# A change to a kernel

A Trainium2 kernel in Tile for eight cores. Each change is traced through the code before it is run; then its result is given, and at the end why.

## The inputs

From the reference program:

~~~python
D_MODEL = 2048
BATCH = 1
SEQ = 256
DEPTH = 1
HEAD_DIM = 128
N_HEADS_DIFF = 6
N_HEADS_MOBA = 4
N_HEADS_DIL = 6
N_SELF_HEADS = N_HEADS_DIFF + N_HEADS_MOBA + N_HEADS_DIL
W_DIFF = N_HEADS_DIFF * HEAD_DIM
W_MOBA = N_HEADS_MOBA * HEAD_DIM
W_DIL = N_HEADS_DIL * HEAD_DIM
MIX_WIDTH = W_DIFF + W_MOBA + W_DIL
DIFF_QK_DIM = HEAD_DIM // 2
Q_BLOCK = 128
MOBA_BLOCK = 256
MOBA_TOPK = 3
MOBA_Q_CHUNK = 64
DIL_PAIRS = ((128, 1), (512, 4), (2048, 16))
DIL_BLOCK = 128
N_BUCKETS = 32
REL_MAX_DIST = 2048
N_MEM = 256
N_MEM_HEADS = 4
MEM_WIDTH = N_MEM_HEADS * HEAD_DIM
D_FF = 5632
CONV_WIDTH = 3
NORM_EPS = 1e-6
NEG_INF = -1e30
kernel_name = 'hybrid_diff_moba_dilated_trunk'
_drawn_inputs = setup_float32
def setup_float32(seed: int = 0) -> dict:
    key = jax.random.key(0)
    ks = jax.random.split(key, 19)
    f32 = jnp.float32
    def w(k, shape, fan_in):
        return jax.random.normal(k, shape, f32) * fan_in ** -0.5
    def gain(k, shape):
        return 1.0 + 0.02 * jax.random.normal(k, shape, f32)
    return {
        'x': jax.random.normal(ks[0], (BATCH, SEQ, D_MODEL), f32),
        'mem': jax.random.normal(ks[1], (BATCH, N_MEM, D_MODEL), f32),
        'w_in': w(ks[2], (DEPTH, D_MODEL, 3 * MIX_WIDTH), D_MODEL),
        'w_out': w(ks[3], (DEPTH, MIX_WIDTH, D_MODEL), MIX_WIDTH),
        'g_mix': gain(ks[4], (DEPTH, D_MODEL)),
        'diff_lambda': 0.1 * jax.random.normal(ks[5], (DEPTH, 4, DIFF_QK_DIM), f32),
        'diff_subln': gain(ks[6], (DEPTH, HEAD_DIM)),
        'rel_bias_table': 0.3 * jax.random.normal(ks[7], (N_BUCKETS, N_SELF_HEADS), f32),
        'g_cross': gain(ks[8], (DEPTH, D_MODEL)),
        'g_mem': gain(ks[9], (DEPTH, D_MODEL)),
        'w_cq': w(ks[10], (DEPTH, D_MODEL, MEM_WIDTH), D_MODEL),
        'w_ckv': w(ks[11], (DEPTH, D_MODEL, 2 * MEM_WIDTH), D_MODEL),
        'w_co': w(ks[12], (DEPTH, MEM_WIDTH, D_MODEL), MEM_WIDTH),
        'g_ffn': gain(ks[13], (DEPTH, D_MODEL)),
        'w_up': w(ks[14], (DEPTH, D_MODEL, 2 * D_FF), D_MODEL),
        'conv_w': w(ks[15], (DEPTH, CONV_WIDTH, D_FF), CONV_WIDTH),
        'conv_b': 0.01 * jax.random.normal(ks[16], (DEPTH, D_FF), f32),
        'w_down': w(ks[17], (DEPTH, D_FF, D_MODEL), D_FF),
        'g_final': gain(ks[18], (D_MODEL,)),
    }
def setup_float32(seed=0):
    import zlib
    import numpy as np
    out = dict(_drawn_inputs(seed))
    spreads = {}
    factors = {'g_mix': 3.32,
     'diff_subln': 5.417,
     'g_cross': 8.0,
     'g_mem': 8.0,
     'g_ffn': 4.043,
     'conv_b': 28.277,
     'g_final': 8.083}
    for name, (base, spread) in spreads.items():
        noise = np.random.default_rng([zlib.crc32(name.encode()), seed]).standard_normal(out[name].shape)
        drawn = base * np.exp(spread * noise) if base else spread * noise
        out[name] = __import__('jax').numpy.asarray(drawn.astype(out[name].dtype))
    for name, factor in factors.items():
        out[name] = (out[name] * factor).astype(out[name].dtype)
    return out
def setup_inputs():
    return {k: jnp.asarray(v).astype(jnp.bfloat16) for k, v in setup_float32(0).items()}
~~~

## The kernel

This version passes the check below. Parts that the changes do not touch are left out, as marked.

~~~python
import math
import ml_dtypes
import numpy as np
import concourse.bass as bass
from concourse import mybir
F32 = mybir.dt.float32
BF16 = mybir.dt.bfloat16
F16 = mybir.dt.float16
F32R = mybir.dt.float32r
ALU = mybir.AluOpType
ACTF = mybir.ActivationFunctionType
AX = mybir.AxisListType
EPS = 1e-6
NEG = -1e30
ALL = ("core_a", "core_b", "hbm")
def input_shard_spec():
    return {
        "mem": (None, ALL, None),
        "w_out": (None, None, ALL),
        "w_cq": (None, None, ("core_a", "core_b")),
        "w_ckv": (None, None, ALL),
        "w_co": (None, None, ALL),
        "conv_w": (None, None, ALL),
        "conv_b": (None, ALL),
        "w_down": (None, ALL, None),
    }
def _bucket(d):
    if d < 16:
        return d
    r = np.float32(np.log(np.float32(d) / np.float32(16.0))) / np.float32(math.log(2048 / 16))
    return min(16 + int(np.float32(r * np.float32(16))), 31)
# ... lines 32 to 67 left out
FT = ((0, 128), (128, 128), (256, 64), (320, 128), (448, 128), (576, 128))
def kernel(tc, ins, outs):
    nc = tc.nc
    V, A, T = nc.vector, nc.scalar, nc.tensor
    RG = [list(range(8))]
# ... lines 73 to 77 left out
    bias_d = nc.dram_tensor("k_biasvec", [2, 384], F32)
# ... lines 79 to 83 left out
    NOSYNC = mybir.DependencyInfo(mybir.DependencyClass.NoSync, mybir.DependencyReason.DATA)
    SYNC = mybir.DependencyInfo(mybir.DependencyClass.Sync, mybir.DependencyReason.DATA)
    with ExitStack() as es:
        pool = es.enter_context(tc.sbuf_pool(name="sb", bufs=1))
        wk = es.enter_context(tc.sbuf_pool(name="wk", bufs=2))
        pp = es.enter_context(tc.psum_pool(name="pp", bufs=8))
        def ps(shape, dt=F32):
            return pp.tile(shape, dt, name="b", tag="b")
        ET = mybir.EngineType
# ... lines 93 to 96 left out
        def load(out, in_, depth=4, after=None):
            d = nc.sync.dma_start(out=out, in_=in_)
            if after is not None:
                tc.add_manual_dep(d.ins, after.ins.name, SYNC, reason="weight stream gate")
            if depth and len(stream) >= depth:
                tc.add_manual_dep(d.ins, stream[-depth].ins.name, SYNC, reason="weight stream window")
            stream.append(d)
            return d
        xr_, w_in = [], pool.tile([128, 16, 768], BF16, name="w_in", tag="wbig")
        for h in range(2):
            xr_.append(pool.tile([128, 2048], BF16, name=f"x_raw{h}", tag=f"xr{h}"))
        cb = pool.tile([128, 264], BF16, name="cb")
# ... lines 109 to 111 left out
        def load_win(k0, k1):
            for j in range(3):
                load(w_in[:, k0:k1, j * 256:(j + 1) * 256], wi[:, k0:k1, bass.ds(head_off[j], 256)], depth=9)
        nc.sync.dma_start(out=xr_[0][:, 0:1024], in_=xsrc[0:128, 0:1024])
        nc.sync.dma_start(out=cb[:], in_=cb_d[:, :])
        grow = pool.tile([16, 4, 128], BF16, name="grow")
        gsrc = [ins[n] if n == "g_final" else ins[n].rearrange("o d -> (o d)")
                for n in ("g_mix", "g_cross", "g_ffn", "g_final")]
        def load_gain(i, q):
            q.dma_start(out=grow[:, i, :], in_=gsrc[i].rearrange("(k p) -> k p", p=128))
        mem4 = wk.tile([128, 512], BF16, name="mem4", tag="ft0")
        cfb = wk.tile([128, 256], BF16, name="cfb", tag="fex")
        cf = pool.tile([128, 256], F32, name="cf")
        blk, grp = cf[:, 0:128], cf[:, 128:256]
        gmem = pool.tile([128, 16], BF16, name="gmem")
        lamr = wk.tile([128, 256], BF16, name="lamr", tag="fex")
        subg = pool.tile([128, 1], BF16, name="subg")
        w_ckv = pool.tile([128, 4, 512], BF16, name="w_ckv", tag="wck")
        wo_src = ins["w_out"].rearrange("o (k p) f -> p (o k) f", p=128)
        tab = pool.tile([32, 2], BF16, name="tab")
        bt = wk.tile([36, 384], BF16, name="bt", tag="ft0")
        flags = pool.tile([128, 8], F32, name="flags")
        cwr = pool.tile([4, 704], BF16, name="cwr")
# ... lines 135 to 147 left out
        m_all = pool.tile([128, 8, 512], F16, name="m_all")
        kv_all = pool.tile([128, 8, 256], F16, name="kv_all")
        o_all = [pool.tile([128, 8, 256], F16, name=f"o_all{h}") for h in range(2)]
        x1_my = [pool.tile([128, 8, 128], F16, name=f"x1_my{h}") for h in range(2)]
        oc_all = [pool.tile([128, 8, 64], BF16, name=f"oc_all{h}") for h in range(2)]
        x2_all = [pool.tile([128, 8, 256], F16, name=f"x2_all{h}") for h in range(2)]
        ss_all = [pool.tile([128, 8, 2], F32, name=f"ss_all{h}") for h in range(2)]
        s1_all = [pool.tile([64, 8, 2], F32, name=f"s1_all{h}") for h in range(2)]
        x2_my = [pool.tile([128, 8, 32], F16, name=f"x2_my{h}") for h in range(2)]
        RBW = ((1024, 1024), (1024, 768, 256))
        rb = [[pool.tile([128, w], BF16, name=f"rb{h}{i}") for i, w in enumerate(RBW[h])] for h in range(2)]
        shared = [m_all, kv_all, *o_all, *x1_my, *s1_all, *oc_all, *x2_all, *ss_all, *x2_my, *rb[0], *rb[1]]
        cc = es.enter_context(tc.collective(replica_groups=RG, shared_outs=[t[:] for t in shared], sems=len(shared) + 6))
        sem_of = {id(t): s for t, s in zip(shared, cc.sems)}
        def gather(dst, src, pat="R p f -> S p R f"):
            s = sem_of[id(dst)]
            inc = cc.remote_dma_broadcast_einops(dst[:], src, remote_sem=s, repeat=pat)
            cc.wait_inc(s, inc, acquire=[dst[:]])
        def alltoall(dst, src, pat="R p S f -> S p R f", sizes=None):
            s = sem_of[id(dst)]
            inc = cc.remote_dma_broadcast_einops(dst[:], src, remote_sem=s, rearrange=pat, sizes=sizes)
            cc.wait_inc(s, inc, acquire=[dst[:]])
        eps_t = pool.tile([128, 1], F32, name="eps_t")
        V.memset(eps_t[:], EPS)
        e128_t = pool.tile([128, 1], F32, name="e128_t")
        V.memset(e128_t[:], 128 * EPS)
        c16 = pool.tile([128, 1], BF16, name="c16")
        V.memset(c16[:], 1.0 / 16)
        c2k = pool.tile([128, 1], BF16, name="c2k")
        V.memset(c2k[:], 1.0 / 2048)
        ones_b = pool.tile([128, 128], BF16, name="ones_b")
        V.memset(ones_b[:], 1.0)
        ones_f = pool.tile([128, 128], F32, name="ones_f")
        V.memset(ones_f[:], 1.0)
        ones_r = pool.tile([128, 128], F32R, name="ones_r")
        V.tensor_copy(ones_r[:], ones_f[:])
        tabb = pool.tile([36, 2], BF16, name="tabb")
        V.memset(tabb[:], 1.0)
        cw = pool.tile([128, 6, 4], F32, name="cw")
        V.memset(cw[:], 0.0)
        gs = pool.tile([128, 6, 258], F16, name="gs")
        V.memset(gs[:, :, 0:2], 0.0)
        gcol = pool.tile([128, 64], F32, name="gcol")
        def gain_cols(i0, i1):
            gps = ps([128, 64], BF16)
            for i in range(i0, i1):
                T.transpose(gps[:, i * 16:(i + 1) * 16], grow[:, i, :], ident[0:16, 0:16])
            V.tensor_copy(gcol[:, i0 * 16:i1 * 16], gps[:, i0 * 16:i1 * 16])
        def rsqrt(out, in_, scale, bias, post=0.0):
            A.activation(out, in_, ACTF.Ln, bias=bias, scale=scale)
            A.activation(out, out, ACTF.Exp, bias=post, scale=-0.5)
        def rsqrt_v(out, in_, eps):
            rsqrt(out, in_, 1.0, (eps_t if eps == EPS else e128_t)[0:in_.shape[0]])
        xT = pool.tile([128, 16, 256], F16, name="xT", tag="xT")
        def x_transpose(h, i):
            tp = ps([128, 8, 128], BF16)
            for k in range(8):
                kk = i * 8 + k
                T.transpose(tp[:, k, :], xr_[h][:, kk * 128:(kk + 1) * 128], ident)
            def evac(a, b, act=False):
                if act:
                    for k in range(i * 8 + a, i * 8 + b):
                        A.activation(xT[:, k, h * 128:(h + 1) * 128], tp[:, k % 8, :], ACTF.Copy, scale=gcol[:, k:k + 1])
                    return
                V.tensor_tensor(xT[:, i * 8 + a:i * 8 + b, h * 128:(h + 1) * 128], tp[:, a:b, :],
                                gcol[:, i * 8 + a:i * 8 + b].unsqueeze(2).broadcast_to([128, b - a, 128]), ALU.mult)
            return evac
        xres = [None, None]
        def x_own(h):
            xo = wk.tile([128, 256], BF16, name="xo", tag="sqv")
            V.tensor_copy(xo[:], xr_[h][:, bass.ds(pid * 256, 256)])
            yield
            tp = ps([128, 2, 128], BF16)
            for c in range(2):
                T.transpose(tp[:, c, :], xo[:, c * 128:(c + 1) * 128], ident)
            xres[h] = pool.tile([128, 2, 128], BF16, name=f"xres{h}")
            V.tensor_copy(xres[h][:], tp[:])
            yield
        rs_x = [None, None]
        qsc = [None, None]
        def x_stat(h):
            s2 = pool.tile([128, 2], F32, name=f"xs2{h}")
            for i in range(2):
                junk = wk.tile([128, 1024], BF16, name="njunk", tag="mid2")
                A.activation(junk[:], xr_[h][:, i * 1024:(i + 1) * 1024], ACTF.Square,
                             scale=2048 ** -0.5, accum_out=s2[:, i:i + 1])
                yield
            ss = pool.tile([128, 1], F32, name=f"xss{h}")
            V.tensor_tensor(ss[:], s2[:, 0:1], s2[:, 1:2], ALU.add)
            rs = pool.tile([128, 1], F32, name=f"xrs{h}")
            rsqrt_v(rs[:], ss[:], EPS)
            rs_x[h] = rs
            bcd[h] = wk.tile([128, 128], F32, name="bcx")
# ... lines 241 to 244 left out
        def qkv(h, k0, k1):
            if k0 == 0:
                qk_ps[h] = ps([128, 4, 128])
                v_ps[h] = ps([128, 256])
            for k in range(k0, k1):
                st, sp = k == 0, k == 15
                xk = xT[:, k, h * 128:(h + 1) * 128]
                for m in range(4):
                    T.matmul(qk_ps[h][:, m, :], w_in[:, k, m * 128:(m + 1) * 128], xk, start=st and m == 0, stop=sp and m == 3)
                T.matmul(v_ps[h][:], xk, w_in[:, k, 512:768], start=st, stop=sp)
        def norm_mem():
            ss = pool.tile([128, 1], F32, name="mss")
            junk = wk.tile([128, 512], F32, name="njunk2", tag="mid2")
            A.activation(junk[:], mem4[:], ACTF.Square, accum_out=ss[:])
            mp = ps([128, 1])
            T.matmul(mp[:], blk, ss[:], start=True, stop=True)
            yield
            rs = pool.tile([128, 1], F32, name="mrs")
            rsqrt_v(rs[:], mp[:], EPS)
            hi = pool.tile([128, 1], BF16, name="mhi")
            V.tensor_copy(hi[:], rs[:])
            lo = pool.tile([128, 1], F32, name="mlo")
            V.tensor_tensor(lo[:], rs[:], hi[:], ALU.subtract)
            dg = wk.tile([128, 2, 128], BF16, name="dg")
            V.tensor_scalar(dg[:, 0, :], ident, rs[:], None, ALU.mult)
            V.tensor_scalar(dg[:, 1, :], ident, lo[:], None, ALU.mult)
            tp = ps([128, 4, 128])
            yield
# ... lines 273 to 277 left out
            ms = pool.tile([128, 512], F16, name="ms")
# ... lines 279 to 281 left out
            tc.add_manual_dep(mi.ins, ev["w_in"].ins.name, SYNC, reason="exchange after the weight loads")
            gather(m_all, ms[:])
            yield
        q_t = pool.tile([128, 2, 256], F32R, name="q_t")
        km = pool.tile([128, 2, 2, 256], F32R, name="km")
        v_t = pool.tile([128, 2, 256], F16, name="v_t")
        rbx = {}
        def x_bcast(h):
            rp = ps([128, 128])
            T.matmul(rp[:], ones_f[:], bcd[h][:], start=True, stop=True)
            fl = ps([128, 1])
            T.matmul(fl[:], flip_f[:], rs_x[h][:], start=True, stop=True)
            q = pool.tile([128, 1], F32, name=f"qsc{h}")
            V.tensor_scalar(q[:], fl[:], flags[:, 0:1], None, ALU.mult)
            qsc[h] = q
            rbx[h] = wk.tile([128, 128], F32, name="rbx")
            V.tensor_copy(rbx[h][:], rp[:])
        def qkv_evac(h):
            t = slice(h * 128, (h + 1) * 128)
            rb_ = rbx[h]
            A.activation(q_t[:, :, t][:, :, ::-1], qk_ps[h][:, 0:2, :], ACTF.Copy)
            yield
            for c in range(2):
                V.scalar_tensor_tensor(km[:, :, c, t], qk_ps[h][:, 2:4, :], flags[:, 1 + c:2 + c],
                                       rb_[:].unsqueeze(1).broadcast_to([128, 2, 128]), ALU.mult, ALU.mult)
                if c == 0:
                    yield
            A.activation(v_t[:, h, :], v_ps[h][:], ACTF.Copy, scale=rs_x[h][:])
            yield
        def attention(h):
            nk = 128 * (h + 1)
            kb = h + 1
            sc = pool.tile([128, 2, 2, 256], F32, name=f"sc{h}", tag="xr0")
            pe_ = wk.tile([128, 2, 2, 256], F16, name="pe")
            nm = wk.tile([128, 4], F32, name="nm")
            rsum = wk.tile([128, 4], F32, name="rsum")
            rr = wk.tile([128, 4], F32, name="rr")
            r1 = wk.tile([128, 2], F32, name="r1")
            dgs = wk.tile([128, 4, 128], F16, name="dgs")
            sps = []
            for hd in range(2):
                sp_ = ps([128, 2, 256])
                for c in range(2):
                    T.matmul(sp_[:, c, 0:nk], q_t[:, hd, h * 128:(h + 1) * 128], km[:, hd, c, 0:nk], start=True, stop=True)
                sps.append(sp_)
            yield
            for hd in range(2):
                sp_ = sps[hd]
                V.scalar_tensor_tensor(sc[:, hd, :, 0:nk], sp_[:, :, 0:nk], qsc[h][:],
                                       bias[:, hd, 256 - nk:256].unsqueeze(1).broadcast_to([128, 2, nk]), ALU.mult, ALU.add)
                yield
                V.tensor_reduce(nm[:, 2 * hd:2 * hd + 2], sc[:, hd, :, 0:nk], AX.X, ALU.max, negate=True)
                if hd == 0:
                    yield
                for c in range(2):
                    i = 2 * hd + c
                    A.activation(pe_[:, hd, c, 0:nk], sc[:, hd, c, 0:nk], ACTF.Exp, bias=nm[:, i:i + 1],
                                 accum_out=rsum[:, i:i + 1])
            yield
            aT = wk.tile([128, 4, 128], F16, name="aT")
            def scale_(hd):
                V.reciprocal(rr[:, 2 * hd:2 * hd + 2], rsum[:, 2 * hd:2 * hd + 2])
                V.tensor_scalar(dgs[:, 2 * hd, :], flip_h[:], rr[:, 2 * hd:2 * hd + 1], None, ALU.mult)
                V.tensor_scalar(dgs[:, 2 * hd + 1, :], flip_h[:], rr[:, 2 * hd + 1:2 * hd + 2], nlam[:], ALU.mult, ALU.mult)
            def mix_(hd):
                tp = ps([128, kb, 128])
                for b in range(kb):
                    for c in range(2):
                        T.matmul(tp[:, b, :], pe_[:, hd, c, b * 128:(b + 1) * 128], dgs[:, 2 * hd + c, :],
                                 start=c == 0, stop=c == 1)
                return tp
            def evac_(hd, tp):
                if h and hd == 0:
                    A.activation(aT[:, hd * kb:(hd + 1) * kb, :], tp[:], ACTF.Copy)
                else:
                    V.tensor_copy(aT[:, hd * kb:(hd + 1) * kb, :], tp[:])
            scale_(0)
# ... lines 359 to 378 left out
            sq = wk.tile([128, 256], BF16, name="osq", tag="sqv")
            A.activation(sq[:], op[:].rearrange("p a t -> p (a t)"), ACTF.Square)
            yield
            mp = ps([128, 256])
            T.matmul(mp[:], ones_d[:], sq[:], start=True, stop=True)
            rs = wk.tile([128, 256], F32, name="ors", bufs=1)
            rsqrt(rs[:], mp[:], 1.0, flags[:, 4:5])
            yield
            ot = wk.tile([128, 256], F16, name="ot")
# ... lines 388 to 394 left out
        def gain_res(h):
            xresg[h] = pool.tile([128, 2, 128], F32, name=f"xresg{h}")
            for c in range(2):
                V.tensor_scalar(xresg[h][:, c, :], xres[h][:, c, :], gown[:, c:c + 1], None, ALU.mult)
        def out_proj(h):
            xp = [ps([128, 128]) for _ in range(2)]
            xf = wk.tile([128, 2, 128], F32, name="x1f")
            xs = wk.tile([128, 4, 2, 128], F16, name="x1s", tag="mid2")
            sq = wk.tile([128, 2, 128], BF16, name="x1sq", tag="sqv")
            for c in range(2):
# ... lines 405 to 407 left out
                yield
                cs = slice(c * 64, (c + 1) * 64)
                V.scalar_tensor_tensor(xs[:, 0, :, cs], xp[c][:].rearrange("p (s t) -> p s t", s=2), gown[:, c:c + 1],
                                       xresg[h][:, c, :].rearrange("p (s t) -> p s t", s=2), ALU.mult, ALU.add)
                ev["x1", h] = V.tensor_copy(xs[:, 1:4, :, cs], xs[:, 0:1, :, cs].broadcast_to([128, 3, 2, 64]))
                V.tensor_tensor(xf[:, c, :], xp[c][:], xres[h][:, c, :], ALU.add)
                A.activation(sq[:, c, :], xf[:, c, :], ACTF.Square)
            alltoall(x1_my[h], xs[:].rearrange("p r s f -> p (r s) f"))
            yield
            sp_ = ps([64, 2])
# ... lines 418 to 420 left out
            sl = wk.tile([64, 4, 2, 2], F32, name="s1l")
            ev["s1", h] = V.tensor_copy(sl[:], sp_[:].unsqueeze(1).unsqueeze(3).broadcast_to([64, 4, 2, 2]))
            alltoall(s1_all[h], sl[:].rearrange("p r s f -> p (r s) f"))
            xg = wk.tile([128, 2, 128], F32, name="x1g")
            for c in range(2):
                A.activation(xg[:, c, :], xf[:, c, :], ACTF.Copy, scale=gown[:, 2 + c:3 + c])
            x1f[h], x1g[h] = xf, xg
            yield
        def cross(h):
# ... lines 430 to 433 left out
            qc = wk.tile([128, 64], F32R, name="qc")
            A.activation(qc[:], qp[:], ACTF.Copy)
            s1 = wk.tile([64, 1], F32, name="cs1")
            V.tensor_reduce(s1[:], s1_all[h][:, :, 0], AX.X, ALU.add)
            rs2 = wk.tile([64, 1], F32, name="crs2")
            rsqrt_v(rs2[:], s1[:], 128 * EPS)
            yield
            sp_ = ps([64, 256])
            T.matmul(sp_[:], qc[:], kc[:], start=True, stop=True)
            mx = wk.tile([64, 1], F32, name="cmx")
            V.tensor_reduce(mx[:], sp_[:], AX.X, ALU.max, negate=True)
            nb = wk.tile([64, 1], F32, name="cnb")
            V.tensor_scalar(nb[:], mx[:], rs2[:], None, ALU.mult)
            pe_ = wk.tile([64, 256], F32, name="cpe", bufs=1)
            sm = wk.tile([64, 1], F32, name="csm")
            A.activation(pe_[:], sp_[:], ACTF.Exp, bias=nb[:], scale=rs2[:], accum_out=sm[:])
            yield
            ri = wk.tile([64, 1], F32, name="cri")
            V.reciprocal(ri[:], sm[:])
            pn = wk.tile([64, 256], F16, name="cpn")
# ... lines 454 to 458 left out
            pT = wk.tile([128, 2, 64], F16, name="cpT")
# ... lines 460 to 464 left out
            oc = wk.tile([128, 64], BF16, name="oc")
            ev["oc", h] = A.activation(oc[:], op[:], ACTF.Copy)
            gather(oc_all[h], oc[:])
            yield
        def cross_out(h):
# ... lines 470 to 474 left out
            x2g = wk.tile([128, 2, 128], F16, name="x2g")
            for c in range(2):
                ev["x2", h] = V.scalar_tensor_tensor(x2g[:, c, :], xp[c][:], gown[:, 2 + c:3 + c], x1g[h][:, c, :], ALU.mult, ALU.add)
            gather(x2_all[h], x2g[:].rearrange("p c t -> p (c t)"))
            yield
            x2r = wk.tile([128, 8, 2, 16], F16, name="x2r")
            sq = wk.tile([128, 2, 128], BF16, name="x2sq", tag="sqv")
            for c in range(2):
                V.tensor_tensor(x2r[:, :, c, :], xp[c][:].rearrange("p (r t) -> p r t", r=8),
                                x1f[h][:, c, :].rearrange("p (r t) -> p r t", r=8), ALU.add)
                A.activation(sq[:, c, :].rearrange("p (r t) -> p r t", r=8), x2r[:, :, c, :], ACTF.Square)
            yield
            sp_ = ps([128, 1])
            for c in range(2):
                T.matmul(sp_[:], sq[:, c, :], c2k[:], start=c == 0, stop=c == 1)
            ssl = wk.tile([128, 2], F32, name="ssl")
            ev["ss", h] = V.tensor_copy(ssl[:], sp_[:].broadcast_to([128, 2]))
            gather(ss_all[h], ssl[:])
            alltoall(x2_my[h], x2r[:].rearrange("p r s t -> p r (s t)"))
            yield
        rs_f = [None, None]
        rsb = [None, None]
        def ffn_norm(h):
            s1 = wk.tile([128, 1], F32, name="fs1")
            fi = V.tensor_reduce(s1[:], ss_all[h][:, :, 0], AX.X, ALU.add)
            rs = wk.tile([128, 1], F32, name="frs")
            rsqrt_v(rs[:], s1[:], EPS)
            rs_f[h] = rs
            ev["fn", h] = fi
            dg = wk.tile([128, 128], F32R, name="bcd")
            V.tensor_scalar(dg[:], ident, rs[:], None, ALU.mult)
            rsb[h] = dg
        def ffn_bcast(h):
            bp = ps([128, 128])
            T.matmul(bp[:], ones_r[:], rsb[h][:], start=True, stop=True)
            rb_ = wk.tile([128, 128], F32, name="frb")
            V.tensor_copy(rb_[:], bp[:])
            rsb[h] = rb_
        UP = ((0, 1152), (128, 1280), (256, None), (768, 384), (896, 512), (1024, 640))
        def up_mm(out, h, lo, k0, k1, first, last):
            for k in range(k0, k1):
                T.matmul(out, w_up[:, k, lo:lo + 128], x2_all[h][:, k // 2, (k % 2) * 128:(k % 2) * 128 + 128],
                         start=first and k == 0, stop=last and k == 15)
        def up_post(h, m0, gp, us):
            o = 2 + 128 * h
            g = gs[:, m0:m0 + 2, :]
            V.tensor_tensor(g[:, :, o:o + 128], gp, rsb[h][:].unsqueeze(1).broadcast_to([128, 2, 128]), ALU.mult)
            t0 = wk.tile([128, 2, 128], F32, name="ft0", tag="ft0")
            for i in range(2):
                A.activation(t0[:, i, :], g[:, i, o:o + 128], ACTF.Identity, bias=cw[:, m0 + i, 3:4], scale=cw[:, m0 + i, 2:3])
            yield
            ex = wk.tile([128, 2, 128], F32, name="fex", tag="fex")
            for j in (1, 2):
                for i in range(2):
                    V.scalar_tensor_tensor(t0[:, i, :], g[:, i, o - j:o - j + 128], cw[:, m0 + i, 2 - j:3 - j], t0[:, i, :],
                                           ALU.mult, ALU.add)
            A.activation(ex[:], t0[:], ACTF.Exp, scale=-1.0)
            A.activation(ex[:], ex[:], ACTF.Ln, bias=1.0)
            A.activation(ex[:], ex[:], ACTF.Exp, scale=-1.0)
            yield
            if us[0] is None:
                V.tensor_tensor(t0[0:64, 0, :], t0[0:64, 0, :], gp[64:128, 0, :], ALU.mult)
                V.tensor_tensor(t0[:, 1, :], t0[:, 1, :], us[1], ALU.mult)
            else:
                V.tensor_tensor(t0[:], t0[:], us[0], ALU.mult)
            V.tensor_tensor(act[h][:, m0:m0 + 2, :], t0[:], ex[:], ALU.mult)
            yield
        def up(h, m0):
            gb, ub = ps([128, 2, 128]), ps([128, 2, 128])
            ms = [i for i in range(2) if UP[m0 + i][1] is not None]
            def mms():
                for i in range(2):
                    for k in (0, 8):
                        up_mm(gb[:, i, :], h, UP[m0 + i][0], k, k + 8, i == 0, i == 1)
                        yield
                for i in ms:
                    for k in (0, 8):
                        up_mm(ub[:, i, :], h, UP[m0 + i][1], k, k + 8, i == ms[0], i == ms[-1])
                        yield
            return mms(), up_post(h, m0, gb[:], (ub[:],) if len(ms) == 2 else (None, ub[:, 1, :]))
        def up_big(h):
            gb, ub = ps([128, 4, 128]), ps([128, 4, 128])
            for k0, k1 in ((0, 4), (4, 8), (8, 12), (12, 14), (14, 16)):
                for i in range(4):
                    up_mm(gb[:, i, :], h, UP[2 + i][0], k0, k1, i == 0, i == 3)
                    yield
                for i in range(1, 4):
                    up_mm(ub[:, i, :], h, UP[2 + i][1], k0, k1, i == 1, i == 3)
                    yield
            posts = (up_post(h, 2, gb[:, 0:2, :], (None, ub[:, 1, :])), up_post(h, 4, gb[:, 2:4, :], (ub[:, 2:4, :],)))
            for _ in range(3):
                for p in posts:
                    next(p)
                    yield
        pbs, last_dn = {}, {}
        def down(h, n):
            parts = ((0, 256), (256, 128), (384, 128)) if h and n == 3 else ((0, 256), (256, 256))
            dps = [ps([128, w]) for _, w in parts]
            for (c, w), dp in zip(parts, dps):
                for m in range(6):
                    T.matmul(dp[:], act[h][:, m, :], w_dn[:, m, n * 512 + c:n * 512 + c + w], start=m == 0, stop=m == 5)
            yield
            for q, ((c, w), dp) in enumerate(zip(parts, dps)):
                i, o = 0, n * 512 + c
                while o >= RBW[h][i]:
                    o -= RBW[h][i]
                    i += 1
                if o == 0:
                    pbs[h] = wk.tile([128, RBW[h][i]], BF16, name="pb", tag="mid2")
                pb = pbs[h]
                if q == 1:
                    A.activation(pb[:, o:o + w], dp[:], ACTF.Copy, scale=rs_f[h][:])
                else:
                    last_dn[h] = V.tensor_scalar(pb[:, o:o + w], dp[:], rs_f[h][:], None, ALU.mult)
                if o + w == RBW[h][i]:
                    alltoall(rb[h][i], pb[:], "R (S q) f -> S (R q) f", sizes={"q": 16})
            yield
        fin = [None, None]
        def final_prep(h):
            xt = wk.tile([128, 2, 16, 8], F16, name="xt", tag="sqv")
            V.tensor_copy(xt[:], x2_my[h][:].rearrange("p r (s t) -> p s t r", s=2))
            yield
            fin[h] = ps([128, 2, 128])
            for s in range(2):
                T.matmul(fin[h][:, s, :], xt[:, s].rearrange("p t r -> p (t r)"), identh[:], start=s == 0, stop=False)
            yield
        def y_view(h):
            return m_all[:].bitcast(BF16).rearrange("p r f -> p (r f)")[:, h * 2048:(h + 1) * 2048].rearrange("p (r f) -> p r f", r=8)
        def final(h):
            fp = fin[h][:].rearrange("p s f -> p (s f)")
            c = 0
            for i, w in enumerate(RBW[h]):
                for o in range(0, w, 256):
                    T.matmul(fp, cb[:, 135 - c:263 - c], rb[h][i][:, o:o + 256], start=False, stop=c == 7)
                    c += 1
                if c < 8:
                    yield
            junk = wk.tile([128, 256], BF16, name="fjunk", tag="sqv")
            ss = wk.tile([128, 1], F32R, name="fss")
            z = wk.tile([128, 256], F16, name="fz", tag="fex")
            with nc.allow_low_precision(reason="sum of squares for a norm, rounded to fp32r"):
                A.activation(junk[:], fp, ACTF.Square, accum_out=ss[:])
            V.tensor_tensor(z[:], fp, gfin[:], ALU.mult)
            yield
            mp = ps([128, 1])
            T.matmul(mp[:], grp_r[:], ss[:], start=True, stop=True)
            rs = wk.tile([128, 1], F32, name="frs3")
            A.activation(rs[:], mp[:], ACTF.Sqrt, bias=eps_t[:])
            y2 = wk.tile([128, 256], BF16, name="y2")
            V.reciprocal(rs[:], rs[:])
            V.tensor_scalar(y2[:], z[:], rs[:], None, ALU.mult)
            for i, (lo, n) in enumerate(YP[h]):
                dst, s = y_view(h)[lo:lo + n], cc.sems[len(shared) + 2 * h + i]
                inc = cc.remote_dma_broadcast_einops(dst, y2[lo:lo + n, :], remote_sem=s, repeat="R p f -> S p R f")
                cc.wait_inc(s, inc, acquire=[dst])
            yield
        YP = (((0, 64), (64, 64)), ((0, 32), (32, 32), (64, 32), (96, 32)))
        def store(h, after=None):
            o = outs[0].rearrange("o t f -> (o t) f")[h * 128:(h + 1) * 128, :]
            yv = y_view(h)
            for i, (lo, n) in enumerate(YP[h]):
                dst = bass.AP(o.tensor, o.offset + 256 * lo, [[256, n], [32768, 8], [1, 256]])
                d = (nc.scalar if h and i % 2 else nc.sync).dma_start(out=dst, in_=yv[lo:lo + n])
                if after is not None:
                    tc.add_manual_dep(d.ins, after.ins.name, SYNC, reason="store after the last exchange")
        def run(gen):
            for _ in gen:
                pass
        def step(gen, n):
            for _ in range(n):
                next(gen)
        def cwt():
            cwp = ps([128, 6, 4], BF16)
            for m, (lo, n) in enumerate(FT):
                T.transpose(cwp[0:n, m, :], cwr[:, lo:lo + n], ident[0:4, 0:4])
            V.tensor_copy(cw[:, 0:2, :], cwp[:, 0:2, :])
            V.tensor_copy(cw[:, 3:6, :], cwp[:, 3:6, :])
            V.tensor_copy(cw[0:64, 2, :], cwp[0:64, 2, :])
        def ckv(k0, k1):
            for k in range(k0, k1):
                T.matmul(kvp[:], w_ckv[:, k // 4, (k % 4) * 128:(k % 4) * 128 + 128], m_all[:, :, k * 32:(k + 1) * 32],
                         start=k == 0, stop=k == 15)
        def warm(n):
            wp = ps([128, 256])
            for _ in range(2 * n):
                T.matmul(wp[:], ident, cb[:, 0:256], start=True, stop=True)
        gown = pool.tile([128, 4], F32, name="gown")
        identh = pool.tile([128, 128], F16, name="identh")
# ... lines 663 to 669 left out
        flip_f = pool.tile([128, 128], F32, name="flip_f")
        V.tensor_copy(flip_f[:, ::-1], ident)
        flip_h = pool.tile([128, 128], F16, name="flip_h")
        V.tensor_copy(flip_h[:], flip_f[:])
        ones_d = pool.tile([128, 128], BF16, name="ones_d")
        V.tensor_scalar(ones_d[:], ones_b[:], flags[:, 5:6], None, ALU.mult)
        V.tensor_copy(cf[:], cfb[:])
        grp_r = pool.tile([128, 128], F32R, name="grp_r")
# ... lines 678 to 684 left out
        bvec = pool.tile([2, 384], F32, name="bvec")
        bps = ps([2, 384])
        T.matmul(bps[:], tabb[:], bt[:], start=True, stop=True)
        V.tensor_copy(bvec[:], bps[:])
        load_win(8, 12)
        load(bias_d[:, :], bvec[:], depth=0)
        mem = norm_mem()
        next(mem)
# ... lines 693 to 702 left out
        next(mem)
        load(xr_[1][:, 0:1024], xsrc[128:256, 0:1024])
        load(xr_[1][:, 1024:2048], xsrc[128:256, 1024:2048])
        bias = pool.tile([128, 2, 256], F32, name="bias")
        bsrc = bias_d[:, :]
        load(bias[:], bass.AP(bsrc.tensor, 0, [[1, 128], [384, 2], [1, 256]]), depth=0)
        for i in (1, 2):
            load_gain(i, nc.scalar)
        nc.scalar.dma_start(out=cwr[0:3, :], in_=ins["conv_w"].rearrange("o j f -> (o j) f"))
        nc.scalar.dma_start(out=cwr[3:4, :], in_=ins["conv_b"][:, :])
        load(w_ckv[:], ins["w_ckv"].rearrange("o (q p j) f -> p (o q) (j f)", p=128, j=4))
        w_out = pool.tile([128, 16, 256], BF16, name="w_out", tag="wo")
        load(w_out[:, 0:8, :], wo_src[:, 0:8, :], depth=3)
        load(w_out[:, 8:16, :], wo_src[:, 8:16, :], depth=2)
        w_up = pool.tile([128, 16, 1408], BF16, name="w_up")
        wu = ins["w_up"].rearrange("o (k p) f -> p (o k) f", p=128)
        def load_up(lo, col, n, ks, after=None, depth=0, kk=4):
            for k0 in ks:
                load(w_up[:, k0:k0 + kk, lo:lo + n], wu[:, k0:k0 + kk, bass.ds(pid * 704 + col, n)], depth=depth, after=after)
                after = None
        lamt = wk.tile([128, 128], F32, name="lamt", tag="fex")
        lsum = pool.tile([128, 2], F32, name="lsum")
# ... lines 725 to 728 left out
        lexp = pool.tile([128, 2], F32, name="lexp")
        A.activation(lexp[:], lsum[:], ACTF.Exp)
        w_cq = pool.tile([128, 16, 128], BF16, name="w_cq")
        wq = ins["w_cq"].rearrange("o (k p) f -> p (o k) f", p=128)
        load(w_cq[:, 0:4, :], wq[:, 0:4, :], depth=2)
        next(stat1)
        qkv(0, 12, 16)
        next(mem)
        lam = pool.tile([128, 1], F32, name="lam")
        V.tensor_scalar(lam[:], lexp[:, 0:1], lexp[:, 1:2], 0.2, ALU.subtract, ALU.add)
        nlam = pool.tile([128, 1], F32, name="nlam")
        V.tensor_scalar(nlam[:], lam[:], flags[:, 3:4], -1.0, ALU.mult, ALU.mult)
        sge = pool.tile([128, 1], F32, name="sge")
        V.tensor_scalar(sge[:], subg[:], flags[:, 7:8], flags[:, 6:7], ALU.mult, ALU.add)
        xe0 = x_transpose(1, 0)
        xe1 = x_transpose(1, 1)
        run(qkv_evac(0))
        xe0(0, 8, True)
        a0 = attention(0)
        step(a0, 5)
# ... lines 749 to 761 left out
        kvs = pool.tile([128, 256], F16, name="kvs")
        ev["kv"] = A.activation(kvs[:], kvp[:], ACTF.Copy)
        gather(kv_all, kvs[:])
        qkv(1, 8, 10)
# ... lines 766 to 779 left out
        next(p0)
        load(w_cq[:, 4:8, :], wq[:, 4:8, :], depth=0, after=ev["o", 0])
        load(w_cq[:, 8:16, :], wq[:, 8:16, :], depth=0)
        a1 = attention(1)
        next(qe)
        late = pool.tile([128, 8, 128], BF16, name="late", tag="xT")
        w_co = late[:, 0:8, :].rearrange("p (k c) f -> p k (c f)", c=2)
        kc = pool.tile([128, 256], F32R, name="kc")
        vcT = pool.tile([128, 256], F16, name="vcT")
# ... lines 789 to 793 left out
        load_up(0, 0, 320, (0,), after=ev["x1", 0])
        load_up(0, 0, 320, (4,), after=ev["s1", 0])
        load(w_co, ins["w_co"].rearrange("o (k p) f -> p (o k) f", p=128), depth=0)
        load_up(0, 0, 320, (8, 12))
        load_up(1152, 5632, 256, (0, 4))
        c0, c1, p1 = cross(0), cross(1), out_proj(1)
        next(c0)
        next(a1)
        next(a1)
        next(c0)
        vtp = ps([128, 2, 128], F16)
        for b in range(2):
# ... lines 806 to 808 left out
        vc = pool.tile([128, 2, 128], F16, name="vc")
        V.tensor_copy(vc[:], vtp[:])
        warm(5)
        next(c0)
        next(a1)
        warm(2)
        next(c0)
        next(c0)
        warm(2)
        next(a1)
        next(a1)
        next(a1)
        warm(2)
        load_up(1152, 5632, 256, (8, 12), after=ev["oc", 0])
        d0, d1 = cross_out(0), cross_out(1)
        next(a1)
        next(a1)
        next(d0)
        load_up(768, 320, 384, (0,), after=ev["x2", 0])
        next(a1)
        next(a1)
        next(a1)
        next(a1)
        next(a1)
        next(d0)
        next(a1)
        warm(4)
        act_ = pool.tile([128, 2, 6, 128], BF16, name="act", tag="wck")
        act = [act_[:, h] for h in range(2)]
        w_dn = pool.tile([128, 6, 2048], BF16, name="w_dn", tag="wbig")
        wd = ins["w_down"].rearrange("o r f -> (o r) f")
        def load_dn(n, after=None):
            for j, lo in enumerate((0, 320)):
                load(w_dn[:, 3 * j:3 * j + 3, n * 512:(n + 1) * 512],
                     wd[lo:lo + 384, n * 512:(n + 1) * 512].rearrange("(m p) f -> p m f", p=128),
                     depth=0 if after else 3, after=after)
                after = None
        ua, pa = up(0, 0)
        step(ua, 2)
        next(d0)
        load_up(320, 5632 + 256, 448, (0,), after=ev["o", 1])
        load_up(320, 5632 + 256, 448, (4,))
        load_up(768, 320, 384, (4,), kk=2)
        step(ua, 2)
        next(p1)
        next(p1)
        next(p1)
        load_up(768, 320, 384, (6,), kk=2, after=ev["x1", 1])
        step(ua, 3)
        next(p1)
        ffn_norm(0)
        load_up(320, 5632 + 256, 448, (8,), after=ev["s1", 1])
        load_up(768, 320, 384, (8,))
        load_up(320, 5632 + 256, 448, (12,))
        load_up(768, 320, 384, (12,), kk=2)
        step(ua, 1)
# ... lines 865 to 882 left out
        gfin = pool.tile([128, 256], BF16, name="gfin")
        gf_ap = gsrc[3].rearrange("(c f) -> c f", c=8)
        load(gfin[:], bass.AP(gf_ap.tensor, gf_ap.offset, [[0, 16], [256, 8], [1, 256]]), depth=0, after=ev["x2", 1])
        step(big, 7)
        next(d1)
# ... lines 888 to 892 left out
        for n in range(4):
            load_dn(n, after=None if n else ev["fn", 1])
        step(big, 1)
        step(ua, 2)
# ... lines 897 to 902 left out
        ub, pb_ = up(1, 2)
        step(ub, 2)
        step(ub, 2)
        next(pa)
        next(pb_)
        step(ub, 2)
        dn = [[down(h, n) for n in range(4)] for h in range(2)]
        next(pa)
        next(dn[0][0])
        next(pb_)
        next(dn[0][0])
        uc, pc = up(1, 4)
        step(uc, 2)
        step(uc, 2)
        next(pb_)
        next(pc)
        run(dn[0][1])
        next(pc)
        next(dn[0][2])
        step(uc, 2)
        step(uc, 2)
        next(dn[0][2])
        next(pc)
        A.preload_act_table_set("sqrt_and_others")
        fp0, fp1 = final_prep(0), final_prep(1)
        next(fp0)
        run(dn[0][3])
        f0, f1 = final(0), final(1)
        next(fp1)
        run(dn[1][0])
        next(fp0)
        next(f0)
        next(f0)
        run(dn[1][1])
        next(f0)
        run(dn[1][2])
        next(dn[1][3])
        next(fp1)
        next(f1)
        next(dn[1][3])
        store(0, after=last_dn[1])
        warm(2)
        next(f1)
        next(f1)
        next(f1)
        store(1)
        region.close()
~~~

## The check

Each version is built for the chip and then run in the instruction-level simulator with its race detector on. The run must end, and the outputs must be finite and agree with the reference within bounds. A version can fail by a data race, a semaphore race, a deadlock, NaN or inf, wrong values, a read of memory that it has not written, or a refusal by the build. The simulator fills memory that was never written with NaN and refuses most reads of bytes that still belong to an earlier tile. Tile gives a tile its slot at its first write; tiles of one tag take their slots in the order in which the code first writes them, while other ready work may be reordered; a deadlock over slots is found when the kernel is built.

## Change 1, to the kernel above

~~~diff
--- before.py
+++ after.py
@@ -538,6 +538,8 @@
             else:
                 V.tensor_tensor(t0[:], t0[:], us[0], ALU.mult)
             V.tensor_tensor(act[h][:, m0:m0 + 2, :], t0[:], ex[:], ALU.mult)
+            if us[0] is None:
+                V.tensor_copy(act[h][64:128, m0, :], act[h][0:64, m0, :])
             yield
         def up(h, m0):
             gb, ub = ps([128, 2, 128]), ps([128, 2, 128])
@@ -567,13 +569,45 @@
                     next(p)
                     yield
         pbs, last_dn = {}, {}
+        dbank, dopen = {}, set()
+        def down_mm(h, n, q, rows, lhs, rhs, last):
+            for j, (c, w) in enumerate(dparts(h, n)):
+                if c // 256 != q:
+                    continue
+                t, o = dbank[h, n][j]
+                T.matmul(t[:, o:o + w], lhs, rhs[:, c - 256 * q:c - 256 * q + w], start=id(t) not in dopen, stop=last)
+                dopen.add(id(t))
+        def dparts(h, n):
+            return ((0, 256), (256, 128), (384, 128)) if h and n == 3 else ((0, 256), (256, 256))
+        def down_full(h, n, q, last):
+            for i, m in enumerate((0, 1, 3, 4, 5)):
+                lo = n * 512 + q * 256
+                down_mm(h, n, q, None, act[h][:, m, :], w_dn[:, i, lo:lo + 256], last and i == 4)
+        def down_half(h, n, q, last=False):
+            rows = slice(64 * q, 64 * q + 64)
+            down_mm(h, n, q, rows, act[h][rows, 2, :], w_dh[rows, n, :], last)
         def down(h, n):
-            parts = ((0, 256), (256, 128), (384, 128)) if h and n == 3 else ((0, 256), (256, 256))
-            dps = [ps([128, w]) for _, w in parts]
-            for (c, w), dp in zip(parts, dps):
-                for m in range(6):
-                    T.matmul(dp[:], act[h][:, m, :], w_dn[:, m, n * 512 + c:n * 512 + c + w], start=m == 0, stop=m == 5)
-            yield
+            parts = dparts(h, n)
+            if n == 0:
+                for k in range(4):
+                    pk = dparts(h, k)
+                    if len(pk) == 2:
+                        t = ps([128, 512])
+                        dbank[h, k] = [(t, 0), (t, 256)]
+                    else:
+                        dbank[h, k] = [(ps([128, w]), 0) for _, w in pk]
+                down_full(h, 0, 0, False)
+                down_full(h, 0, 1, False)
+                for a, b in ((0, 1), (2, 3)):
+                    down_half(h, a, 0)
+                    down_half(h, b, 1)
+                    down_half(h, b, 0)
+                    down_half(h, a, 1, a == 0)
+            else:
+                down_full(h, n, 0, len(parts) == 3)
+                down_full(h, n, 1, True)
+            yield
+            dps = [t[:, o:o + w] for (t, o), (_, w) in zip(dbank[h, n], parts)]
             for q, ((c, w), dp) in enumerate(zip(parts, dps)):
                 i, o = 0, n * 512 + c
                 while o >= RBW[h][i]:
@@ -583,9 +617,9 @@
                     pbs[h] = wk.tile([128, RBW[h][i]], BF16, name="pb", tag="mid2")
                 pb = pbs[h]
                 if q == 1:
-                    A.activation(pb[:, o:o + w], dp[:], ACTF.Copy, scale=rs_f[h][:])
+                    A.activation(pb[:, o:o + w], dp, ACTF.Copy, scale=rs_f[h][:])
                 else:
-                    last_dn[h] = V.tensor_scalar(pb[:, o:o + w], dp[:], rs_f[h][:], None, ALU.mult)
+                    last_dn[h] = V.tensor_scalar(pb[:, o:o + w], dp, rs_f[h][:], None, ALU.mult)
                 if o + w == RBW[h][i]:
                     alltoall(rb[h][i], pb[:], "R (S q) f -> S (R q) f", sizes={"q": 16})
             yield
@@ -836,13 +870,17 @@
         act_ = pool.tile([128, 2, 6, 128], BF16, name="act", tag="wck")
         act = [act_[:, h] for h in range(2)]
         w_dn = pool.tile([128, 6, 2048], BF16, name="w_dn", tag="wbig")
+        w_dh = w_dn[:, 5, 0:1024].rearrange("p (n f) -> p n f", n=4)
         wd = ins["w_down"].rearrange("o r f -> (o r) f")
         def load_dn(n, after=None):
-            for j, lo in enumerate((0, 320)):
-                load(w_dn[:, 3 * j:3 * j + 3, n * 512:(n + 1) * 512],
-                     wd[lo:lo + 384, n * 512:(n + 1) * 512].rearrange("(m p) f -> p m f", p=128),
+            for m0, m1, lo in ((0, 2, 0), (2, 5, 320)):
+                load(w_dn[:, m0:m1, n * 512:(n + 1) * 512],
+                     wd[lo:lo + 128 * (m1 - m0), n * 512:(n + 1) * 512].rearrange("(m p) f -> p m f", p=128),
                      depth=0 if after else 3, after=after)
                 after = None
+            if n == 0:
+                for q in range(2):
+                    load(w_dh[64 * q:64 * q + 64], wd[256:320, :].rearrange("p (n q f) -> q p n f", n=4, q=2)[q], depth=3)
         ua, pa = up(0, 0)
         step(ua, 2)
         next(d0)
~~~

### Trace

**1. Hunks.**
- `up_post`: for `us[0] is None`, a VectorE copy of `act[h][0:64, m0, :]` into `act[h][64:128, m0, :]`.
- `down`: new `down_mm`, `down_full`, `down_half`, `dparts`, `dbank`, `dopen`. Two 256-column parts now share one `[128, 512]` PSUM tile of tag `b`, and `down(h, 0)` opens the tiles of all four n.
- Evacuation: `dp` becomes a slice rather than a tile.
- `load_dn`: `w_dn` planes 0 to 4 hold rows 0–255 and 320–703. Plane 5, columns 0–1023, becomes `w_dh`, filled by two 64-partition loads.

**2. The act copy.** Does the upper half hold anything needed? `FT` entry 2 is `(256, 64)`, and `cw[64:128, 2, :]` stays 0 from the memset, so `act[64:128, 2]` was t0 = 0 times `ex`. The copy replaces those zeros by the 64 real rows. It follows the multiply that writes all 128 partitions, and Tile tracks both. It has one SBUF input, bf16 to bf16, starting at partitions 0 and 64. Only m0 = 2 takes this branch, since `UP[2]` is the only entry with None. If a K=128 matmul still read plane 2 the sum would change, but `down_full` runs `(0, 1, 3, 4, 5)`. Sound.

**3. Weights.** `for m0, m1, lo in ((0, 2, 0), (2, 5, 320))`: planes 0, 1 take rows 0–255; planes 2, 3, 4 take rows 320–447, 448–575 and 576–703. `enumerate((0, 1, 3, 4, 5))` gives i = 2 for m = 3, rows 320–447, matching `FT`. For `w_dh`, `"p (n q f) -> q p n f"` with n=4, q=2 gives f=256, so partition 64q+p, index n, f holds row 256+p, column 512n+256q+f. `down_half(h, n, q)` reads `w_dh[64q:64q+64, n, :]` against `act` rows 64q onward, which hold the same 64 activations. Every product appears once. Plane 5 columns 1024–2047 are never written; does anything read them? `w_dh` stops at 1024 and `down_full` stops at i = 4, so no. All four n of `w_dh` are loaded inside the n = 0 call.

**4. Accumulation bits.** On h = 0, `down_full(0,0,0)` issues its first matmul into tile 0 with start, then `dopen` holds the id. `down_full(0,0,1)` finds it present, so its first matmul has no start. The Trainium skill's PSUM page says a start clears the bits of the whole 2 KiB bank, and a later matmul without it overwrites where bits are clear; so columns 256–511 are overwritten, then accumulated. Tile 1 is opened by `down_half(h, 1, 1)` on columns 256–511, tile 2 by half (2,0), tile 3 by half (3,1). M is 128 in each, so all four quadrants are cleared. The later fulls accumulate. For h = 1, n = 3, three separate tiles each get their own start. Could an id be reused? `dbank` keeps the tiles alive. Each tile's last matmul carries stop: tile 0 in `down_half(h, 0, 1, True)`, others in `down_full(h, n, 1, True)`, and the 256-wide tile of (1,3) through `len(parts) == 3`. The numbers are right if every write lands.

**5. PSUM slots.** Eight slots, one bank each. At `dn[0][0]`: four for h = 0, two for `pb_`, two for `pa`, which by that point may have finished (lines 897–902 are left out). `uc` then needs two; `pa`'s three steps appear to be finished, and tile 0 is evacuated first. At `run(dn[1][0])` the h = 0 tiles have been evacuated, and `pc` has run three steps; h = 1 takes 3 + 3 = 6. Tile 0 of h = 1 is released in the same run, leaving 5; `fin[0]` makes 6. Each `run(dn[1][n])` frees one before `mp` and `fin[1]`. No wait points to a later release in printed code.

**6. Row tiles.** A half has K = 64: q = 0 starts at partition 0, q = 1 at 64. These are different row groups of the array, and the tensor engine page of the Trainium skill says such matmuls run concurrently, starts about 4 ns apart. Does the order keep them off one bank? By hand for `(a, b) = (0, 1)`:
- half(0,0): rows 0–63, bank of tile 0, columns 0–255.
- half(1,1): rows 64–127, bank of tile 1, columns 256–511.
- half(1,0): rows 0–63, bank of tile 1, columns 0–255.
- half(0,1): rows 64–127, bank of tile 0, columns 256–511.

The first pair uses two banks, and so does the pair of third and fourth. The second and third are adjacent, lie in different row groups and both write tile 1. The third needs only row group 0–63, which half(0,0) leaves about one start offset before half(1,1) is done. So half(1,0) may begin while half(1,1) is still writing.

**7. Is that pair ordered by anything?** Both are TensorE instructions on one tile, so Tile gives queue order only. FIFO issue, and completion in order, does not keep two row groups from writing in the same cycle. The PSUM page of the Trainium skill says different row tiles cannot access one bank at the same time, and that software must keep them apart; disjoint columns do not help, since the conflict is by bank and quadrant. Both outputs cover partitions 0–127, so all quadrants coincide. `down_half` adds no dependency, and `tc.add_manual_dep` is absent there. In the old code each part had its own tile, and every matmul used K = 128.

**8. Other trips.** For (2, 3) with h = 0, half(3,1) is followed by half(3,0) on the same `[128, 512]` tile: the same conflict. For h = 1 the (0, 1) pair repeats it; (1,3) escapes because its parts are three tiles. Between `down_full` and the halves, the full matmul uses both row groups, so it is not free to run beside either.

**9. Evacuation.** `dp` is a slice of the tile; VectorE reads q = 0 and ScalarE q = 1 of one bank, which Tile serializes because they lie in one tile. That costs time only.

**10. Forecast.** Layout, bits, loads and slots appear right. The fault is that half(1,1) and half(1,0) write one PSUM bank from two row tiles with nothing between them, on the first call of `down(0, 0)`. It should be reported as a PSUM bank conflict, a race; wrong values would come only if it went unreported. The remaining doubt is whether the detector treats in-order matmuls from two row tiles as ordered.

Verdict before the run: it fails with a data race (chance of passing: 22 in 100).

### Result

The version failed with a data race.

~~~text
concourse.bass_interp.WorkerRaceCondition: Worker process crashed during simulation: 1 (exit code 1), 2 (exit code 1), 3 (exit code 1), 4 (exit code 1), 5 (exit code 1), 6 (exit code 1), 7 (exit code 1), 8 (exit code 1)
Worker 1 raised bass_rust.PsumBankConflict: PSUM bank conflict (core 0): PE WRITE(b_1452) and the earlier PE WRITE(b_1452) both use PSUM bank 4, partitions 0-31, and nothing orders them: the earlier instruction is PE instruction #1469 and engine PE is only synchronized with PE instructions through #1317. PSUM collision: two Tensor Engine matmuls from different row tiles (stationary operands at SBUF partitions 64 and 0, tiling mode 64x128) write the same PSUM bank quadrant (partitions 0-127 and 0-127) without ordering. The PE array runs different row tiles of one tiling mode concurrently; on tr [cut]
Prior Instruction I-1466 :  PE Matmult wait:S[DMAHW5_88]>=128 out=[dt.float32@b_1452_set+256:[[512, 128], [1, 256]]] in=[dt.bfloat16@w_dn_902_set+796928:[[12288, 64], [1, 256]], dt.bfloat16@act_901_set+98560:[[1536, 64], [1, 128]]] start_tensor_calc=True stop_tensor_calc=False tile_size=(64, 128) tile_position=(64, 0) ldweights=False  layer=timed_kernel
Current Instruction I-1467 :  PE Matmult out=[dt.float32@b_1452_set:[[512, 128], [1, 256]]] in=[dt.bfloat16@w_dn_902_set+10496:[[12288, 64], [1, 256]], dt.bfloat16@act_901_set+256:[[1536, 64], [1, 128]]] start_tensor_calc=False stop_tensor_calc=False tile_size=(64, 128) tile_position=(0, 0) ldweights=False  layer=timed_kernel
Prior Instruction Traceback:
File "kernel.py", line 949, in kernel
next(dn[0][0])
File "kernel.py", line 603, in down
down_half(h, b, 1)
File "kernel.py", line 588, in down_half
down_mm(h, n, q, rows, act[h][rows, 2, :], w_dh[rows, n, :], last)
~~~

## Trying a fix

Steps 6 to 8 found it: `down_half(h, b, 1)`, row tile 64, and `down_half(h, b, 0)`, row tile 0, are I-1466 and I-1467 on `b_1452`, bank 4; PE is ordered only through #1317. One bank per column part, and halves issued per n, mend every trip.

~~~diff
--- before.py
+++ after.py
@@ -589,22 +589,9 @@
         def down(h, n):
             parts = dparts(h, n)
-            if n == 0:
-                for k in range(4):
-                    pk = dparts(h, k)
-                    if len(pk) == 2:
-                        t = ps([128, 512])
-                        dbank[h, k] = [(t, 0), (t, 256)]
-                    else:
-                        dbank[h, k] = [(ps([128, w]), 0) for _, w in pk]
-                down_full(h, 0, 0, False)
-                down_full(h, 0, 1, False)
-                for a, b in ((0, 1), (2, 3)):
-                    down_half(h, a, 0)
-                    down_half(h, b, 1)
-                    down_half(h, b, 0)
-                    down_half(h, a, 1, a == 0)
-            else:
-                down_full(h, n, 0, len(parts) == 3)
-                down_full(h, n, 1, True)
+            dbank[h, n] = [(ps([128, w]), 0) for _, w in parts]
+            for q in range(2):
+                down_full(h, n, q, False)
+            for q in range(2):
+                down_half(h, n, q, True)
             yield
             dps = [t[:, o:o + w] for (t, o), (_, w) in zip(dbank[h, n], parts)]
~~~

Each bank now receives halves from one row tile only: q = 0 from partitions 0, q = 1 from 64, so the packed pair never shares a bank. Start falls on the first full matmul of each tile and stop on its half. Slots return to two per call, three for (1, 3), as in the passing kernel. The remaining doubt is a fault behind the first one, in the half weights, the copy or a reused slot. Chance of passing: 86 in 100.

The patched version was refused by the build.

~~~text
(Matmult: I-1670)Source Kernel "test_kernel:timed_kernel"File "kernel.py",line 641 [INTERNAL_ERROR] [NCC_IXCG864] ISA check failed - Please open a support ticket at https:/issues/new. You may also be able to obtain more information using the 'XLA_IR_DEBUG' and 'XLA_HLO_DEBUG' environment variables.
~~~

### A second try, on top of the first

The run shows no trace of the bank conflict; the build now refuses one matmul, so the first patch is not disproved, but its simulation is not shown. Counting from line 588, `down_mm` in `down_half`, line 641 is `T.matmul(mp[:], grp_r[:], ss[:], start=True, stop=True)` in `final`. It multiplies two F32R operands and produces one column. The message names no field, so the illegal one is inferred: likely the F32R form with a single moving column, the only printed matmul of that shape; why the same line passed before is not shown. Single-column products with F32 operands, `blk` with `ss` and `flip_f` with `rs_x`, exist in the passing kernel. A repair can keep the values and leave the F32R form; an F32 view of both operands does that.

~~~diff
--- before.py
+++ after.py
@@ -639,5 +639,5 @@
             yield
             mp = ps([128, 1])
-            T.matmul(mp[:], grp_r[:], ss[:], start=True, stop=True)
+            T.matmul(mp[:], grp_r[:].bitcast(F32), ss[:].bitcast(F32), start=True, stop=True)
             rs = wk.tile([128, 1], F32, name="frs3")
             A.activation(rs[:], mp[:], ACTF.Sqrt, bias=eps_t[:])
~~~

The line takes the F32 single-column form that the kernel already builds elsewhere, with the same stored bits, so the result can only gain precision. The tile-per-part layout stays and should keep row tiles apart. The main risk is that the refusal rests on something other than the F32R form, since the message names no field; a fault in the halves that only simulation shows is the smaller one. Chance of passing: 58 in 100.

The patched version passed the check.

The pass confirms that the build takes the F32 view and that the detector accepts one tile per part; it was not run on a chip. The conflict is cured, and opening all four n in `down(h, 0)` is given up. Why the F32R line was refused stays unproven. "Each bank now receives halves from one row tile only" holds per tile: a reused slot may serve the other row tile, after evacuation.

## Why change 1 failed

The deciding rule comes from the message: different row tiles of one tiling mode may not write one bank and quadrant without ordering; neither disjoint columns nor queue order supplies it. Before the change every matmul here used K = 128, and each part had its own tile.

The pages describe this failure on a chip: error 1004 at four or more columns per matmul (256 here), so a run on a chip would be expected to end with that error.

For the second fault the runs bear out only this much: the build refused the `grp_r` matmul with F32R operands and one moving column, and took it with the same bits viewed as F32. The field that the build objected to is not named, and the kernel before the change built with that line.

The trace in hindsight. The forecast was right. Steps 6 and 7 decided it: they name exactly the pair half(1,1), half(1,0), and the message confirms it. Step 8's repeats on later trips were not reached.

Step 9 is false for one trip: "VectorE reads q = 0 and ScalarE q = 1 of one bank". With h = 1, n = 3, `dparts` gives three parts in three tiles, hence three banks, and q = 2 also goes to VectorE. It had no bearing on the result.

Step 5 rests partly on left-out lines for `pa`. The result settles the doubt in step 10: the detector does not take queue order as ordering two row tiles. The refusal of the `grp_r` matmul appeared only in a repaired version, and no step of the trace looked at that line.

To carry over. When a K=128 matmul is split into half-K matmuls at partitions 0 and 64, list the row tiles that write each PSUM bank. Writes from two different row tiles of one tiling mode to the same bank and quadrant need an ordering or separate banks, even in disjoint columns of one tile.
